# A change to a kernel

A Trainium2 kernel in Tile for eight cores. Each change is traced through the code before it is run; then its result is given, and at the end why.

## The inputs

From the reference program:

~~~python
D_MODEL = 1024
BATCH = 1
SEQ = 512
DEPTH = 2
HEAD_DIM = 64
BLOCK = 128
A_GROUPS = ((128, 1), (512, 4), (2048, 16))
A_HEADS = 8
A_TOTAL_HEADS = len(A_GROUPS) * A_HEADS
B_Q_HEADS = 8
B_KV_HEADS = 2
B_WINDOW = 128
C_HEADS = 8
C_Q_RANK = 256
C_KV_RANK = 128
C_NOPE = 64
C_ROPE = 32
C_V = 64
ROPE_BASE = 10000.0
REL_BUCKETS = 32
REL_MAX_DIST = 2048
N_REL_HEADS = A_TOTAL_HEADS + B_Q_HEADS
N_BRANCH = 3
BRANCH_WIDTH = 512
D_FF = 2816
CONV_WIDTH = 3
ALPHA = (2 * DEPTH) ** 0.25
BETA = (8 * DEPTH) ** -0.25
LN_EPS = 1e-5
RMS_EPS = 1e-6
NEG = -1e30
A_QKV_COLS = len(A_GROUPS) * 3 * A_HEADS * HEAD_DIM
B_Q_COLS = B_Q_HEADS * HEAD_DIM
B_KV_COLS = 2 * B_KV_HEADS * HEAD_DIM
C_DQ_COLS = C_Q_RANK
C_DKV_COLS = C_KV_RANK + C_ROPE
GATE_COLS = N_BRANCH * D_MODEL
D_IN = IN_SPLITS[-1] + GATE_COLS
kernel_name = "hybrid_dilated_swa_mla_convglu_block"
_drawn_inputs = setup_float32
def setup_float32(seed: int = 0) -> dict:
    key = jax.random.key(0)
    ks = jax.random.split(key, 20)
    f32 = jnp.float32
    nrm = lambda k, shape, scale: jax.random.normal(k, shape, f32) * scale
    return {
        'x': jax.random.normal(ks[0], (BATCH, SEQ, D_MODEL), f32),
        'rel_table': nrm(ks[1], (REL_BUCKETS, N_REL_HEADS), 0.2),
        'w_in': nrm(ks[2], (DEPTH, D_MODEL, D_IN), D_MODEL ** -0.5),
        'b_gate': nrm(ks[3], (DEPTH, GATE_COLS), 0.01),
        'sinks': nrm(ks[4], (DEPTH, B_Q_HEADS), 0.5),
        'q_norm_g': 1.0 + nrm(ks[5], (DEPTH, C_Q_RANK), 0.05),
        'kv_norm_g': 1.0 + nrm(ks[6], (DEPTH, C_KV_RANK), 0.05),
        'w_uq': nrm(ks[7], (DEPTH, C_Q_RANK, C_HEADS * (C_NOPE + C_ROPE)), C_Q_RANK ** -0.5),
        'w_ukv': nrm(ks[8], (DEPTH, C_KV_RANK, C_HEADS * (C_NOPE + C_V)), C_KV_RANK ** -0.5),
        'w_branch': nrm(ks[9], (DEPTH, N_BRANCH, BRANCH_WIDTH, D_MODEL), BRANCH_WIDTH ** -0.5 * BETA),
        'w_out': nrm(ks[10], (DEPTH, D_MODEL, D_MODEL), D_MODEL ** -0.5 * BETA),
        'ln1_g': 1.0 + nrm(ks[11], (DEPTH, D_MODEL), 0.05),
        'ln1_b': nrm(ks[12], (DEPTH, D_MODEL), 0.01),
        'w_ffn_up': nrm(ks[13], (DEPTH, D_MODEL, 2 * D_FF), D_MODEL ** -0.5),
        'conv_w': nrm(ks[14], (DEPTH, CONV_WIDTH, 2 * D_FF), CONV_WIDTH ** -0.5),
        'conv_b': nrm(ks[15], (DEPTH, 2 * D_FF), 0.01),
        'w_ffn_down': nrm(ks[16], (DEPTH, D_FF, D_MODEL), D_FF ** -0.5 * BETA),
        'ln2_g': 1.0 + nrm(ks[17], (DEPTH, D_MODEL), 0.05),
        'ln2_b': nrm(ks[18], (DEPTH, D_MODEL), 0.01),
    }
def setup_float32(seed=0):
    import zlib
    import numpy as np
    out = dict(_drawn_inputs(seed))
    spreads = {}
    factors = {'rel_table': 8.0,
     'b_gate': 8.0,
     'sinks': 8.0,
     'q_norm_g': 8.0,
     'kv_norm_g': 8.0,
     'w_uq': 2.96,
     'ln1_b': 3.887,
     'conv_b': 8.0,
     'ln2_b': 4.029}
    for name, (base, spread) in spreads.items():
        noise = np.random.default_rng([zlib.crc32(name.encode()), seed]).standard_normal(out[name].shape)
        drawn = base * np.exp(spread * noise) if base else spread * noise
        out[name] = __import__('jax').numpy.asarray(drawn.astype(out[name].dtype))
    for name, factor in factors.items():
        out[name] = (out[name] * factor).astype(out[name].dtype)
    return out
def setup_inputs():
    return {k: jnp.asarray(v).astype(jnp.bfloat16) for k, v in setup_float32(0).items()}
~~~

## The kernel

This version passes the check below. Parts that the changes do not touch are left out, as marked.

~~~python
import math
import ml_dtypes
import numpy as np
import concourse.bass as bass
from concourse import mybir
BF = mybir.dt.bfloat16
F32 = mybir.dt.float32
HF = mybir.dt.float16
A = mybir.AluOpType
AF = mybir.ActivationFunctionType
AX = mybir.AxisListType.X
G = [list(range(8))]
NEG = -1e30
ALPHA = 4.0 ** 0.25
# ... lines 15 to 18 left out
def _dbg(name, ap):
    pass
# ... lines 21 to 39 left out
def kernel(tc, ins, outs):
    nc = tc.nc
    bf = ml_dtypes.bfloat16
    pid = nc.partition_id()
    sync, vec, act, pool, pe = nc.sync, nc.vector, nc.scalar, nc.gpsimd, nc.tensor
# ... lines 45 to 52 left out
    L = oh_np.shape[1]
    causal_T = np.where(p[None, :] >= p[:, None], 0.0, NEG).astype(np.float32)
    causal_Q = causal_T.T.copy()
    cst_np = np.concatenate([ident_np, np.ones((128, 128), np.float32), perm_np.reshape(128, 512), causal_T, causal_Q,
# ... lines 57 to 65 left out
    rope_q = np.concatenate([np.ones((64, 512), np.float32), np.concatenate([cos, cos], 1).T, np.concatenate([-sin, sin], 1).T], 0)
    rope_q_d = nc.inline_tensor(np.ascontiguousarray(rope_q), name="cst_rq")
    mask4_np = (p[:, None] % 4 == np.arange(4)[None, :]).astype(np.float32) / 16
    mask4_d = nc.inline_tensor(mask4_np, name="cst_m4")
    scratch = nc.dram_tensor("toep", [128, L], BF)
    with tc.sbuf_pool(name="cst", bufs=1) as cp, tc.sbuf_pool(name="wgt", bufs=1) as wp, \
            tc.sbuf_pool(name="sb", bufs=1) as sb, tc.psum_pool(name="ps", bufs=1) as pp:
# ... lines 73 to 78 stand in the diff
        cst = cp.tile([128, cst_np.shape[1]], BF, name="cst")
        sync.dma_start(out=cst[:, 0:256], in_=cst_d[:, 0:256])
        ident = cst[:, 0:128]
        ones = cst[:, 128:256]
        perm = cst[:, 256:768].rearrange("p (b i) -> p b i", b=4)
        cauT = cst[:, 768:896]
        cauQ = cst[:, 896:1024]
        negt = cst[:, 1024:1152]
# ... lines 87 to 93 stand in the diff
        def ld(**kw):
            d = sync.dma_start(**kw)
            if turn[0] is not None:
                after(d, turn[0])
        def load_c(l):
            t = wp.tile([128, 8, 416], BF, name="w_c")
            src = ins["w_in"][l, :, 5376:5792].rearrange("(k p) n -> p k n", p=128)
            for h in range(2):
                ld(out=t[:, 4 * h:4 * h + 4, :], in_=src[:, 4 * h:4 * h + 4, :])
            return t
        def load_in(l):
            src = ins["w_in"][l].rearrange("(k p) n -> p k n", p=128)
            a = lambda g, w: g * 1536 + w * 512 + pid * 64
            bq = 4608 + pid * 64
            bk = 5120 + (pid // 4) * 64
            bv = 5248 + (pid // 4) * 64
# ... lines 110 to 117 left out
        def load_gate(l):
            src = ins["w_in"][l].rearrange("(k p) n -> p k n", p=128)
# ... lines 120 to 125 left out
        def load_cu(l):
            wuq = wp.tile([128, 2, 128], BF, name="w_uq")
            ld(out=wuq[:, :, 0:96], in_=ins["w_uq"][l].rearrange("(k p) n -> p k n", p=128)[:, :, bass.ds(pid * 96, 96)])
            wukv = wp.tile([128, 128], BF, name="w_ukv")
            ld(out=wukv[:], in_=ins["w_ukv"][l][:, bass.ds(pid * 128, 128)])
            return wuq, wukv
        def load_br(l):
            wb = wp.tile([128, 3, 8, 128], BF, name="w_br")
            src = ins["w_branch"][l].rearrange("b (h d) n -> d b h n", d=64)
# ... lines 135 to 137 left out
            wo = wp.tile([128, 8, 128], BF, name="w_o")
            ld(out=wo[:], in_=ins["w_out"][l].rearrange("(k p) n -> p k n", p=128)[:, :, bass.ds(pid * 128, 128)])
            return wb, wo
        def load_ff(l):
            wu = wp.tile([128, 8, 704], BF, name="w_u")
            src = ins["w_ffn_up"][l].rearrange("(k p) n -> p k n", p=128)
            for h in range(2):
                ld(out=wu[:, :, 352 * h:352 * h + 352], in_=src[:, :, bass.ds(pid * 352 + 2816 * h, 352)])
            wd = wp.tile([128, 3, 1024], BF, name="w_d")
# ... lines 147 to 155 left out
        ropek = cp.tile([64, 64], F32, name="ropek")
# ... lines 157 to 161 left out
        w_c = load_c(0)
        sync.dma_start(out=cst[:, 256:1280], in_=cst_d[:, 256:1280])
        w_t = load_in(0)
# ... lines 165 to 173 left out
        nhalf = cp.tile([128, 4], F32, name="nhalf")
# ... lines 175 to 178 left out
        w_g = load_gate(0)
# ... lines 180 to 186 left out
        for l in range(2):
            for h in range(2):
                off = pid * 352 + 2816 * h
# ... lines 190 to 194 left out
        xT = sb.tile([128, 8, 512], HF, name="xT", tag="xT")
# ... lines 196 to 204 left out
        xres = sb.tile([128, 512], F32, name="xres", tag="xres")
        pool.tensor_copy(xres[:], xT[:, bass.ds(pid, 1), :].rearrange("p o t -> p (o t)"))
        rtb = cp.tile([33, 4, 128], BF, name="rtb")
        vec.tensor_copy(rtb[:], rt[:].unsqueeze(2).to_broadcast([33, 4, 128]))
        tv = cp.tile([128, L], BF, name="tv")
        for g in range(4):
            o0, o1 = int(oh_off[g]), int(oh_off[g + 1])
            ps = psum("ps_tv", "g")
# ... lines 213 to 217 left out
        for g in range(4):
            t = cp.tile([128, widths[g]], BF, name=f"bT{g}")
            src = bass.AP(scratch[:, :].tensor, int(oh_off[g]) + 127, [[L - 1, 128], [1, widths[g]]])
            pool.dma_start(out=t[:], in_=src)
            bT.append(t)
        pm = cp.tile([128, 70], F32, name="pm")
# ... lines 224 to 234 stand in the diff
            vec.tensor_copy(pmc[:], ps[:, 0:48])
            vec.tensor_scalar(pmch[:], ps[:, 0:48], 0.5, None, op0=A.mult)
        col = lambda i: pm[:, i:i + 1]
        bQ = []
        def build_bq():
            for g in range(4):
                wide = widths[g] == 256
                t = cp.tile([128, 512 if wide else 128], BF, name=f"bQ{g}")
                ps = psum("ps_bq", "g")
                pe.matmul(ps[:, 0:128], lhsT=bT[g][:, 0:128], rhs=ident, start=True, stop=True)
                if wide:
                    pe.matmul(ps[:, 128:256], lhsT=bT[g][:, 128:256], rhs=ident, start=True, stop=True)
# ... lines 247 to 253 left out
        v0b = cp.tile([128, 4, 2, 65], HF, name="v0b")
        v12 = cp.tile([128, 4, 2, 65], HF, name="v12")
        vC = cp.tile([128, 4, 65], HF, name="vC")
        vec.memset(v0b[:], 1.0)
        vec.memset(v12[:], 1.0)
# ... lines 259 to 274 stand in the diff
            pool.tensor_copy(wuq[:, :, 96:112], wuq[:, :, 80:96])
            pool.tensor_copy(wuq[:, :, 112:128], wuq[:, :, 64:80])
            with tc.collective(replica_groups=G, shared_outs=[ev_c[:]] + [o[:] for o in oev], sems=4, stream="att") as cc:
                s_c, s_o = cc.sems[0], cc.sems[1:]
# ... lines 279 to 306 stand in the diff
                act.copy(chl[:, 0, :], cn[:])
                vec.tensor_tensor(chl[:, 1, :], cn[:], chl[:, 0, :], op=A.subtract)
                ps = psum("ps_ct", "o")
                for j in range(8):
                    pe.matmul(ps[:, 64 * j:64 * j + 64], lhsT=chl[:, j // 4, 128 * (j % 4):128 * (j % 4) + 128], rhs=ident[0:64, 0:64],
                              start=(j == 0), stop=(j == 7), skip_group_check=True)
                vec.tensor_copy(csend[:].rearrange("p a b -> p (a b)"), ps[:])
                inc = cc.remote_dma_broadcast_einops(ev_c[:], csend[:], remote_sem=s_c, repeat="R p a b -> S p a R b")
                cc.wait_inc(s_c, inc, acquire=[ev_c[:]])
                _dbg(f"csend{l}", csend)
                qk = []
                for j in range(4):
# ... lines 319 to 328 stand in the diff
                    qk.append(t)
                q01, k01, q2b, k2b = qk
                xr = xT[:].rearrange("p k (i r) -> p k r i", r=4)
                ps = psum("ps_v", "g")
# ... lines 333 to 346 stand in the diff
                mod4 = lambda t, lo: t[lo:lo + 64, :].rearrange("p (i r) -> p r i", r=4)
                def s_band(q, k, lo, bq, name):
                    out = []
                    for hb in range(2):
                        ps = psum(name)
                        bias = bq[:] if hb == 0 else bq[:, 256:512].unsqueeze(1).to_broadcast([128, 2, 256])
                        pe.matmul(ps[:], lhsT=ident, rhs=bias, start=True, stop=False, skip_group_check=True)
                        for u in range(2):
                            qb = 2 * hb + u
                            lt = q[lo:lo + 64, 128 * qb:128 * qb + 128]
                            if qb == 0:
                                pe.matmul(ps[:, 128:256], lhsT=lt, rhs=k[lo:lo + 64, 0:128], start=False, stop=True, skip_group_check=True)
                            else:
                                pe.matmul(ps[:, 256 * u:256 * u + 256], lhsT=lt, rhs=k[lo:lo + 64, 128 * qb - 128:128 * qb + 128],
                                          start=False, stop=True, skip_group_check=True)
# ... lines 362 to 404 left out
                rq = sb.tile([128, 512], F32, name="rq")
# ... lines 406 to 454 left out
                def shift_a(o, kb, w):
                    o = o.rearrange("p (i r) -> p r i", r=4)
                    for r in range(4):
                        pe.matmul(o[:, r, :], lhsT=stat_bc(nA, r), rhs=id16[:, 32 * kb:32 * kb + w // 4], start=False, stop=True, skip_group_check=True)
                def shift_b(o, kb, w):
                    for u in range(w // 128):
                        pe.matmul(o[:, 128 * u:128 * u + 128], lhsT=stat_bc(mBb, kb + u), rhs=id16, start=False, stop=True, skip_group_check=True)
                if l:
                    nxt(first_p)
                p1 = p_dil(q01, k01, 64, bT[1], nA, "pt1")
                p2 = p_dil(q2b, k2b, 0, bT[2], nA, "pt2")
                p0 = p_band(q01, k01, 0, bT[0], shift_a, "pt0")
                pB = p_band(q2b, k2b, 64, bT[3], shift_b, "ptB")
                th = []
# ... lines 469 to 478 stand in the diff
                    if extra is not None:
                        vec.tensor_tensor(rl[:], po[:, :, 64], extra[:], op=A.add)
                        vec.reciprocal(rl[:], rl[:])
                    else:
                        vec.reciprocal(rl[:], po[:, :, 64])
                    on = sb.tile([128, 4, 64], HF, name=f"on{b}")
                    vec.tensor_tensor(on[:], po[:, :, 0:64], bcast(rl[:], 64), op=A.mult)
                    pt = psum("ps_ot")
                    if mod:
                        for r in range(4):
                            for h in range(2):
                                pe.matmul(pt[64 * h:64 * h + 64, 0:256].rearrange("p (i r) -> p r i", r=4)[:, r, :], lhsT=on[:, r, :],
                                          rhs=ident[:, 64 * h:64 * h + 64], start=(r == 0), stop=True, skip_group_check=True)
                    else:
                        for tb in range(4):
                            h, c = tb // 2, 128 * (tb % 2)
                            pe.matmul(pt[64 * h:64 * h + 64, c:c + 128], lhsT=on[:, tb, :], rhs=ident, start=(tb % 2 == 0), stop=True, skip_group_check=True)
                    vec.tensor_copy(osend[b][:], pt[:, 0:256])
                    inc = cc.remote_dma_broadcast_einops(oev[b][:], osend[b][:], remote_sem=s_o[b], repeat="R p f -> S p R f")
                    cc.wait_inc(s_o[b], inc, acquire=[oev[b][:]])
# ... lines 499 to 521 left out
                for qbs in ((3,), (0, 2), (1,)):
                    ps = psum("ps_sc")
                    off = 0
# ... lines 525 to 529 left out
                    off = 0
# ... lines 531 to 537 left out
                for kbs in ((0,), (1, 3), (2,)):
                    ps = psum("ps_pc")
                    t = sb.tile([128, 512], HF, name=f"pC{kbs[0]}")
                    off = 0
                    for i, kb in enumerate(kbs):
                        n = 512 - 128 * kb
                        for i2, (kk, qq) in enumerate(((kC, qC), (kCl, qC), (kC, qCl))):
                            pe.matmul(ps[:, off:off + n], lhsT=kk[:, 128 * kb:128 * kb + 128], rhs=qq[:, 128 * kb:512],
                                      start=(i == 0 and i2 == 0), stop=False, skip_group_check=True)
                        pe.matmul(ps[:, off:off + 128], lhsT=ident, rhs=cauT, start=False, stop=False, skip_group_check=True)
                        for qb in range(kb, 4):
                            c = off + 128 * (qb - kb)
                            pe.matmul(ps[:, c:c + 128], lhsT=stat_bc(nC, qb), rhs=id16, start=False, stop=True, skip_group_check=True)
                        pC[kb] = t[:, off:off + n]
                        off += n
                    act.activation(t[:, 0:off], ps[:, 0:off], AF.Exp, scale=C_SCALE)
                ps = psum("ps_o", "o")
                po = ps[:, 0:260].rearrange("p (b e) -> p b e", b=4)
                for qb in range(4):
                    for kb in range(qb + 1):
# ... lines 558 to 563 stand in the diff
                for R in range(8):
                    for h in range(2):
                        pe.matmul(pss[h][:, 0:256], lhsT=wb[64 * h:64 * h + 64, b, R, :], rhs=oev[b][64 * h:64 * h + 64, R, :],
                                  start=(R == 0), stop=(R == 7))
                t = sb.tile([128, 512], HF, name=f"prod{b}")
                for h in range(2):
                    vec.scalar_tensor_tensor(t[:, 256 * h:256 * h + 256], th[b][:, 256 * h:256 * h + 256], 1.0, pss[h][:, 0:256], op0=A.add, op1=A.mult)
# ... lines 571 to 577 stand in the diff
                    sl = slice(256 * h, 256 * h + 256)
                    vec.tensor_tensor(ms[:, sl], pr_[2][:, sl], pr_[1][:, sl], op=A.add)
# ... lines 580 to 638 stand in the diff
                    sl = slice(256 * h, 256 * h + 256)
                    for m in range(8):
                        ps = psum("ps_d")
                        for j in range(3):
                            pe.matmul(ps[:, 0:256], lhsT=wd[0:ms_[j], j, 128 * m:128 * m + 128], rhs=hT[j][0:ms_[j], sl], start=(j == 0), stop=(j == 2))
                        if m % 2:
                            vec.tensor_copy(P[h][:, m, :], ps[:, 0:256])
                        else:
# ... lines 647 to 727 stand in the diff
            if W1:
# ... lines 729 to 752 stand in the diff
~~~

## The check

Each version is built for the chip and then run in the instruction-level simulator with its race detector on. The run must end, and the outputs must be finite and agree with the reference within bounds. A version can fail by a data race, a semaphore race, a deadlock, NaN or inf, wrong values, a read of memory that it has not written, or a refusal by the build. The simulator fills memory that was never written with NaN and refuses most reads of bytes that still belong to an earlier tile. Tile gives a tile its slot at its first write; tiles of one tag take their slots in the order in which the code first writes them, while other ready work may be reordered; a deadlock over slots is found when the kernel is built.

## Change 1, to the kernel above

~~~diff
--- before.py
+++ after.py
@@ -73,6 +73,8 @@
         BUFS = {"a": 5, "o": 1, "g": 2}
         def psum(name, tag="a"):
             return pp.tile([128, 512], F32, name=name, tag=tag, bufs=BUFS[tag])
+        def bcast(ap2, n):
+            return ap2.unsqueeze(2).to_broadcast([ap2.shape[0], ap2.shape[1], n])
         def after(dma, ins):
             tc.add_manual_dep(dma.ins, ins.ins.name,
                               mybir.DependencyInfo(mybir.DependencyClass.Sync, mybir.DependencyReason.DATA), reason="load turn")
@@ -87,7 +89,7 @@
         id16 = cst[:, 1152:1280]
         inv_n = cp.tile([128, 1], BF, name="inv_n")[:]
         vec.memset(inv_n, 1.0 / 1024.0)
-        xnat = sb.tile([128, 4, 1024], BF, name="xnat", tag="P")
+        xnat = sb.tile([128, 4, 1024], BF, name="xnat", tag="ev")
         for tb in range(4):
             sync.dma_start(out=xnat[:, tb, :], in_=ins["x"][0, 128 * tb:128 * tb + 128, :])
         turn = [None]
@@ -224,11 +226,38 @@
         pmc = cp.tile([128, 48], F32, name="pmc")
         pmh = cp.tile([128, 6], F32, name="pmh")
         pmch = cp.tile([128, 48], F32, name="pmch")
+        pmb = cp.tile([128, 64], BF, name="pmb")
+        vgb = cp.tile([128, 2, 16, 2], BF, name="vgb")
+        dgc, dgL = {}, {}
+        gbrow = cp.tile([2, 1024], BF, name="gbrow")
+        sync.dma_start(out=gbrow[0:1, :], in_=ins["ln2_g"][1].unsqueeze(0))
+        sync.dma_start(out=gbrow[1:2, :], in_=ins["ln2_b"][1].unsqueeze(0))
+        def diag(eng, l, hf):
+            if l not in dgc:
+                dgc[l] = cp.tile([128, 2, 9, 128], HF, name="dgc")
+            c0 = 12 * (2 * l + hf)
+            eng.tensor_tensor(dgc[l][:, hf, :, :], ident.unsqueeze(1).to_broadcast([128, 9, 128]),
+                              bcast((pmch if hf else pmc)[:, c0:c0 + 9], 128), op=A.mult)
+        def scale_w(eng, dst, src, gi, k0, k1):
+            n = src.shape[2]
+            eng.tensor_tensor(dst[:, k0:k1, :], src[:, k0:k1, :], bcast(pmb[:, gi + k0:gi + k1], n), op=A.mult)
+        def corr_rows(dst, l, which, parts):
+            ps = psum("ps_cr", "g")
+            off = 0
+            for w, c0, c1 in parts:
+                for k in range(8):
+                    pe.matmul(ps[0:2, off:off + c1 - c0], lhsT=vgb[:, which, 8 * l + k, :], rhs=w[:, k, c0:c1],
+                              start=(k == 0), stop=(k == 7), skip_group_check=True)
+                off += c1 - c0
+            act.copy(dst, ps[0:2, 0:off])
         def params_a():
             ps = psum("ps_pm", "g")
             pe.matmul(ps[:, 0:70], lhsT=prA[:], rhs=ident[0:70, 0:70], start=True, stop=True)
             vec.tensor_copy(pm[:], ps[:, 0:70])
             vec.tensor_scalar(pmh[:], ps[:, 64:70], 0.5, None, op0=A.mult)
+            vec.tensor_copy(pmb[:], ps[:, 0:64])
+            vec.tensor_copy(vgb[:, :, :, 0], pmb[:].rearrange("p (w s k) -> p w s k", w=2, s=2)[:, :, 0, :])
+            vec.tensor_copy(vgb[:, :, :, 1], pmb[:].rearrange("p (w s k) -> p w s k", w=2, s=2)[:, :, 1, :])
         def params_b():
             ps = psum("ps_pm", "g")
             pe.matmul(ps[:, 0:48], lhsT=prB[:], rhs=ident[0:48, 0:48], start=True, stop=True)
@@ -259,16 +288,18 @@
         vec.memset(vC[:], 1.0)
         cn = cp.tile([64, 512], F32, name="cn")
         vec.memset(cn[:], 0.0)
-        def bcast(ap2, n):
-            return ap2.unsqueeze(2).to_broadcast([ap2.shape[0], ap2.shape[1], n])
         def stat_bc(m, j):
             return m[:, j:j + 1].to_broadcast([128, 128])
-        def layer(l, xT, xres, W, nxt):
+        def layer(l, X, W, nxt):
             if l:
-                w_c, w_t, w_g, (wuq, wukv), (wb, wo) = (W[k_] for k_ in ("c", "t", "g", "cu", "br"))
+                w_c, w_t, w_g = W["cS"], W["tS"], W["gS"]
+                (wuq, wukv), (wb, wo) = W["cu"], W["br"]
+                xT, xres, rB, rst, msr = X["y"], X["xr"], X["rB"], X["rst"], X["msr"]
+                crow = W["crow"]
             else:
                 w_c, w_t, w_g, (wuq, wukv), (wb, wo), (wu, wd) = W
-            ev_c = sb.tile([128, 8, 8, 64], HF, name="ev_c")
+                xT, xres = X
+            ev_c = sb.tile([128, 8, 8, 64], HF, name="ev_c", tag="ev")
             oev = [sb.tile([128, 8, 256], HF, name=f"oev{b}") for b in range(3)]
             osend = [sb.tile([128, 256], HF, name=f"osend{b}") for b in range(3)]
             csend = sb.tile([128, 8, 64], HF, name="csend")
@@ -279,28 +310,59 @@
                 xo = sb.tile([128, 8, 64], HF, name="xo")
                 pc = psum("ps_c", "o")
                 pst_ = [psum("ps_t") for _ in range(4)] if l else [None] * 4
-                def mm_t(j, k):
-                    pe.matmul(pst_[j][:], lhsT=w_t[j][:, k, :], rhs=xT[:, k, :], start=(k == 0), stop=(k == 7))
-                for k in range(8):
-                    (pool if l else vec).tensor_copy(xo[:, k, :], xT[:, k, bass.ds(pid * 64, 64)])
-                    pe.matmul(pc[0:64, 0:416], lhsT=xo[:, k, :], rhs=w_c[:, k, :], start=(k == 0), stop=(k == 7))
-                    if l:
+                if l:
+                    for h in range(2):
+                        if h:
+                            vec.tensor_copy(xo[:], xT[:, :, bass.ds(pid * 64, 64)])
+                            own = sb.tile([2, 64], HF, name="own")
+                            vec.tensor_copy(own[:], msr[:, bass.ds(pid * 64, 64)])
+                            rown = sb.tile([1, 64], HF, name="rown")
+                            vec.tensor_copy(rown[:], rB[0:1, bass.ds(pid * 64, 64)])
+                            for k in range(8):
+                                pe.matmul(pc[0:64, 0:416], lhsT=xo[:, k, :], rhs=w_c[:, k, :], start=(k == 0), stop=False, skip_group_check=True)
+                            pe.matmul(pc[0:64, 0:416], lhsT=own[:], rhs=crow[:, 0:416], start=False, stop=True, skip_group_check=True)
+                            prm = psum("ps_rm", "g")
+                            pe.matmul(prm[0:64, 4:5], lhsT=rown[:], rhs=ones[0:1, 0:1], start=True, stop=True, skip_group_check=True)
+                            for r in range(4):
+                                pe.matmul(prm[:, r:r + 1], lhsT=rB[0:1, :].rearrange("p (i r) -> p r i", r=4)[:, r, :], rhs=ones[0:1, 0:1],
+                                          start=False, stop=True, skip_group_check=True)
+                            rm = sb.tile([128, 4], F32, name="rm")
+                            rc = sb.tile([64, 2], F32, name="rc")
+                            vec.tensor_copy(rc[:, 0:1], prm[0:64, 4:5])
+                            vec.tensor_copy(rm[:], prm[:, 0:4])
+                            vec.tensor_tensor(rc[:, 1:2], rc[:, 0:1], rc[:, 0:1], op=A.mult)
+                            rk = sb.tile([64, 64], F32, name="rk")
+                            vec.tensor_scalar(rk[:], ropek[:], rc[:, 0:1], None, op0=A.mult)
                         for j in range(4):
-                            mm_t(j, k)
+                            for k in range(8):
+                                pe.matmul(pst_[j][:, 256 * h:256 * h + 256], lhsT=w_t[j][:, k, :], rhs=xT[:, k, 256 * h:256 * h + 256],
+                                          start=(k == 0 and h == 0), stop=False, skip_group_check=True)
+                    for j in range(4):
+                        pe.matmul(pst_[j][:], lhsT=crow[:, 416 + 128 * j:544 + 128 * j], rhs=msr[:], start=False, stop=True, skip_group_check=True)
+                else:
+                    rk = ropek
+                    for k in range(8):
+                        vec.tensor_copy(xo[:, k, :], xT[:, k, bass.ds(pid * 64, 64)])
+                        pe.matmul(pc[0:64, 0:416], lhsT=xo[:, k, :], rhs=w_c[:, k, :], start=(k == 0), stop=(k == 7))
                 ps = pc
                 ss = sb.tile([64, 2], F32, name="c_ss")
                 junk = sb.tile([64, 256], BF, name="c_junk")
                 act.activation(junk[:], ps[0:64, 0:256], AF.Square, scale=1.0 / 16.0, accum_out=ss[:, 0:1])
                 act.activation(junk[:, 0:128], ps[0:64, 256:384], AF.Square, scale=128.0 ** -0.5, accum_out=ss[:, 1:2])
                 rs = sb.tile([64, 2], F32, name="c_rs")
-                vec.tensor_scalar(ss[:], ss[:], 1e-6, None, op0=A.add)
+                if l:
+                    vec.tensor_scalar(ss[:], ss[:], rc[:, 1:2], 1e-6, op0=A.mult, op1=A.add)
+                else:
+                    vec.tensor_scalar(ss[:], ss[:], 1e-6, None, op0=A.add)
                 pool.tensor_tensor(rs[:], ss[:], nhalf[0:64, 0:2], op=A.pow)
+                if l:
+                    vec.tensor_scalar(rs[:], rs[:], rc[:, 0:1], None, op0=A.mult)
                 vec.scalar_tensor_tensor(cn[:, 0:256], ps[0:64, 0:256], rs[:, 0:1], gqk[:, l, 0:256], op0=A.mult, op1=A.mult)
                 vec.scalar_tensor_tensor(cn[:, 256:384], ps[0:64, 256:384], rs[:, 1:2], gqk[:, l, 256:384], op0=A.mult, op1=A.mult)
                 kr = sb.tile([64, 2, 32], F32, name="c_kr")
-                vec.tensor_tensor(kr[:, 0, :], ps[0:64, 384:416], ropek[:, 0:32], op=A.mult)
-                vec.tensor_tensor(kr[:, 1, 0:16], ps[0:64, 400:416], ropek[:, 32:48], op=A.mult)
-                vec.tensor_tensor(kr[:, 1, 16:32], ps[0:64, 384:400], ropek[:, 48:64], op=A.mult)
+                vec.tensor_tensor(kr[:, 0, :], ps[0:64, 384:416], rk[:, 0:32], op=A.mult)
+                vec.tensor_tensor(kr[:, 1, 0:16], ps[0:64, 400:416], rk[:, 32:48], op=A.mult)
+                vec.tensor_tensor(kr[:, 1, 16:32], ps[0:64, 384:400], rk[:, 48:64], op=A.mult)
                 vec.tensor_tensor(cn[:, 448:480], kr[:, 0, :], kr[:, 1, :], op=A.add)
                 vec.tensor_copy(cn[:, 480:512], cn[:, 448:480])
                 chl = sb.tile([64, 2, 512], HF, name="chl")
@@ -319,10 +381,12 @@
                     if not l:
                         pst_[j] = psum("ps_t")
                         for k in range(8):
-                            mm_t(j, k)
+                            pe.matmul(pst_[j][:], lhsT=w_t[j][:, k, :], rhs=xT[:, k, :], start=(k == 0), stop=(k == 7))
                     ps = pst_[j]
                     t = sb.tile([128, 512], HF, name=f"qk{j}")
-                    if j % 2 == 0:
+                    if l:
+                        vec.scalar_tensor_tensor(t[:], ps[:], 1.0 if j % 2 else 0.125, rB[:], op0=A.mult, op1=A.mult)
+                    elif j % 2 == 0:
                         act.activation(t[:], ps[:], AF.Copy, scale=0.125)
                     else:
                         vec.tensor_copy(t[:], ps[:])
@@ -333,14 +397,27 @@
                 for tb in range(4):
                     for k in range(8):
                         pe.matmul(ps[:, 128 * tb:128 * tb + 128], lhsT=xT[:, k, 128 * tb:128 * tb + 128], rhs=w_t[4][:, k, :],
-                                  start=(k == 0), stop=(k == 7))
-                vec.tensor_copy(v0b[:, :, :, 0:64], ps[:].rearrange("p (t w d) -> p t w d", t=4, w=2))
+                                  start=(k == 0), stop=(k == 7 and not l))
+                    if l:
+                        pe.matmul(ps[:, 128 * tb:128 * tb + 128], lhsT=msr[:, 128 * tb:128 * tb + 128], rhs=crow[:, 928:1056], start=False, stop=True)
+                vps = ps[:].rearrange("p (t w d) -> p t w d", t=4, w=2)
+                if l:
+                    vec.tensor_tensor(v0b[:, :, :, 0:64], vps, rst[:].unsqueeze(2).unsqueeze(3).to_broadcast([128, 4, 2, 64]), op=A.mult)
+                else:
+                    vec.tensor_copy(v0b[:, :, :, 0:64], vps)
                 ps = psum("ps_v", "g")
                 for r in range(4):
                     for k in range(8):
                         pe.matmul(ps[:, 128 * r:128 * r + 128], lhsT=xr[:, k, r, :], rhs=w_t[5][:, k, :],
-                                  start=(k == 0), stop=(k == 7))
-                act.copy(v12[:, :, :, 0:64], ps[:].rearrange("p (t w d) -> p t w d", t=4, w=2))
+                                  start=(k == 0), stop=(k == 7 and not l))
+                    if l:
+                        pe.matmul(ps[:, 128 * r:128 * r + 128], lhsT=msr[:].rearrange("p (i r) -> p r i", r=4)[:, r, :], rhs=crow[:, 1056:1184],
+                                  start=False, stop=True)
+                vps = ps[:].rearrange("p (t w d) -> p t w d", t=4, w=2)
+                if l:
+                    vec.tensor_tensor(v12[:, :, :, 0:64], vps, rm[:].unsqueeze(2).unsqueeze(3).to_broadcast([128, 4, 2, 64]), op=A.mult)
+                else:
+                    act.copy(v12[:, :, :, 0:64], vps)
                 if not l:
                     build_bq()
                     params_a()
@@ -469,10 +546,28 @@
                 for b in range(3):
                     ps = psum("ps_g", "g")
                     for k in range(8):
-                        pe.matmul(ps[:], lhsT=w_g[b][:, k, :], rhs=xT[:, k, :], start=(k == 0), stop=(k == 7))
+                        pe.matmul(ps[:], lhsT=w_g[b][:, k, :], rhs=xT[:, k, :], start=(k == 0), stop=(k == 7 and not l))
                     t = sb.tile([128, 512], HF, name=f"th{b}")
-                    act.activation(t[:], ps[:], AF.Tanh, scale=0.5, bias=pmh[:, 3 * l + b:3 * l + b + 1])
+                    gsrc = ps
+                    if l:
+                        pe.matmul(ps[:], lhsT=crow[:, 1184 + 128 * b:1312 + 128 * b], rhs=msr[:], start=False, stop=True)
+                        gsrc = t
+                        vec.tensor_tensor(t[:], ps[:], rB[:], op=A.mult)
+                    act.activation(t[:], gsrc[:], AF.Tanh, scale=0.5, bias=pmh[:, 3 * l + b:3 * l + b + 1])
                     th.append(t)
+                if l:
+                    wu, wd = W["ff"]
+                    diag(pool, 1, 0)
+                    diag(pool, 1, 1)
+                    dgL[0] = wp.tile([128, 8, 128], HF, name="dgL", tag="w_t0")
+                    pool.tensor_tensor(dgL[0][:], ident.unsqueeze(1).to_broadcast([128, 8, 128]), bcast(pmb[:, 40:48], 128), op=A.mult)
+                else:
+                    params_b()
+                    diag(pool, 0, 0)
+                    diag(vec, 0, 1)
+                wuS = wp.tile([128, 8, 704], HF, name="wuS")
+                for q_ in range(2):
+                    scale_w(pool, wuS, wu, 8 * l, 2 * q_, 2 * q_ + 2)
                 def finish(ps, extra, b, mod):
                     po = ps[:, 0:260].rearrange("p (b e) -> p b e", b=4)
                     rl = sb.tile([128, 4], F32, name=f"rl{b}")
@@ -558,6 +653,9 @@
                         c = 128 * (qb - kb)
                         pe.matmul(po[:, qb, :], lhsT=pC[kb][:, c:c + 128], rhs=vC[:, kb, :], start=(qb == 0 and kb == 0), stop=True, skip_group_check=True)
                 finish(ps, None, 2, False)
+            crow_u = wp.tile([2, 704], HF, name="crow_u")
+            for hf in range(2):
+                corr_rows(crow_u[:, 352 * hf:352 * hf + 352], l, 0, [(wu, 352 * hf, 352 * hf + 352)])
             pr_ = []
             for b in range(3):
                 pss = [psum("ps_b") for _ in range(2)]
@@ -571,7 +669,7 @@
                 if b == 1:
                     vec.tensor_tensor(t[:], t[:], pr_[0][:], op=A.add)
                 pr_.append(t)
-            mev = [sb.tile([128, 8, 256], HF, name=f"mev{h}") for h in range(2)]
+            mev = [sb.tile([128, 8, 256], HF, name=f"mev{h}", tag=f"md{h}") for h in range(2)]
             ms = sb.tile([128, 512], HF, name="ms")
             with tc.collective(replica_groups=G, shared_outs=[m[:] for m in mev], sems=2, stream="mrg") as cc:
                 for h in range(2):
@@ -580,59 +678,65 @@
                     inc = cc.remote_dma_broadcast_einops(mev[h][:], ms[:, sl], remote_sem=cc.sems[h], repeat="R p f -> S p R f")
                     cc.wait_inc(cc.sems[h], inc, acquire=[mev[h][:]])
             _dbg(f"ms{l}", ms)
+            for q_ in range(2):
+                scale_w(vec, wuS, wu, 8 * l, 4 + 2 * q_, 6 + 2 * q_)
             def mix(h, ps):
                 for k in range(8):
                     pe.matmul(ps[:, 0:256], lhsT=wo[:, k, :], rhs=mev[h][:, k, :], start=(k == 0), stop=(k == 7))
-            x1T, x1 = norm(l, 0, mix, xres, 2.0 * ALPHA, 4e-5)
-            _dbg(f"x1T{l}", x1T)
-            if l:
-                wu, wd = W["ff"]
+            N1 = norm(l, 0, mix, xres, 2.0 * ALPHA, 4e-5)
             ms_ = (128, 128, 96)
             hT = [sb.tile([128, 512], HF, name=f"hT{j}") for j in range(3)]
             up = {}
-            def mm_u(j, hf, k):
-                c0, m = 352 * hf + 128 * j, ms_[j]
-                return pe.matmul(up[j, hf][0:m, :], lhsT=wu[:, k, c0:c0 + m], rhs=x1T[:, k, :], start=(k == 0), stop=(k == 7))
-            def conv(j, hf, t, c0, c1):
-                m, ps, pc_ = ms_[j], up[j, hf], (pmch if hf else pmc)
-                cw = lambda tap: pc_[0:m, 12 * (2 * l + hf) + 3 * tap + j:12 * (2 * l + hf) + 3 * tap + j + 1]
-                act.activation(t[0:m, c0:c1], ps[0:m, c0:c1], AF.Identity, scale=cw(2), bias=cw(3))
-                for tap, d in ((1, 1), (0, 2)):
-                    a = max(c0, d)
-                    vec.scalar_tensor_tensor(t[0:m, a:c1], ps[0:m, a - d:c1 - d], cw(tap), t[0:m, a:c1], op0=A.mult, op1=A.add)
-            def glu(j, cv, c0, c1):
+            U = [sb.tile([128, 2, 514], HF, name=f"U{j}") for j in range(3)]
+            for u_ in U:
+                pool.memset(u_[:, :, 0:2], 0.0)
+            y1, rB1, msr1 = N1["y"], N1["rB"], N1["msr"]
+            def mains(j, h):
                 m = ms_[j]
-                tg = sb.tile([128, 512], HF, name="tg", tag=f"tg{j % 2}")
-                act.activation(tg[0:m, c0:c1], cv[0][0:m, c0:c1], AF.Tanh, scale=0.5)
-                vec.tensor_tensor(cv[1][0:m, c0:c1], cv[0][0:m, c0:c1], cv[1][0:m, c0:c1], op=A.mult)
-                vec.scalar_tensor_tensor(hT[j][0:m, c0:c1], tg[0:m, c0:c1], 1.0, cv[1][0:m, c0:c1], op0=A.add, op1=A.mult)
-            if not l:
-                params_b()
-            for hf in range(2):
-                up[0, hf] = psum("ps_u")
-            first_u = None
-            for k in range(8):
+                ps = up[j, h] = psum("ps_u")
+                first = None
                 for hf in range(2):
-                    i_ = mm_u(0, hf, k)
-                    first_u = first_u or i_
-            for j in (1, 2):
-                for hf in (1, 0):
-                    up[j, hf] = psum("ps_u")
+                    c0 = 352 * hf + 128 * j
                     for k in range(8):
-                        mm_u(j, hf, k)
-            for j in range(2):
-                cv = [sb.tile([128, 512], HF, name=f"cv{hf}", tag=f"cv{hf}{j}") for hf in range(2)]
+                        i_ = pe.matmul(ps[0:m, 256 * hf:256 * hf + 256], lhsT=wuS[:, k, c0:c0 + m], rhs=y1[:, k, 256 * h:256 * h + 256],
+                                       start=(hf == 0 and k == 0), stop=False, skip_group_check=True)
+                        first = first or i_
                 for hf in range(2):
-                    conv(j, hf, cv[hf], 0, 512)
-                glu(j, cv, 0, 512)
-            cv = [sb.tile([128, 512], HF, name=f"cv{hf}", tag=f"cv{hf}0") for hf in range(2)]
-            conv(2, 1, cv[1], 0, 512)
-            for h in range(2):
-                conv(2, 0, cv[0], 256 * h, 256 * h + 256)
-                glu(2, cv, 256 * h, 256 * h + 256)
+                    c0 = 352 * hf + 128 * j
+                    pe.matmul(ps[0:m, 256 * hf:256 * hf + 256], lhsT=crow_u[:, c0:c0 + m], rhs=msr1[:, 256 * h:256 * h + 256],
+                              start=False, stop=True, skip_group_check=True)
+                vec.tensor_tensor(U[j][0:m, :, 2 + 256 * h:258 + 256 * h], ps[0:m, :].rearrange("p (a t) -> p a t", a=2),
+                                  rB1[0:m, 256 * h:256 * h + 256].unsqueeze(1).to_broadcast([m, 2, 256]), op=A.mult)
+                return first
+            def conv_glu(j, h):
+                m = ms_[j]
+                ps = psum("ps_k", "g")
+                for hf in range(2):
+                    for tap in range(3):
+                        c0 = 256 * h + tap
+                        pe.matmul(ps[0:m, 256 * hf:256 * hf + 256], lhsT=dgc[l][0:m, hf, 3 * tap + j, 0:m], rhs=U[j][0:m, hf, c0:c0 + 256],
+                                  start=(hf == 0 and tap == 0), stop=(tap == 2), skip_group_check=True)
+                bg, bv = 24 * l + 9 + j, 24 * l + 21 + j
+                tg = sb.tile([128, 256], HF, name="tg", tag=f"tg{(j + h) % 2}")
+                gg = sb.tile([128, 256], HF, name="gg", tag=f"gg{(j + h) % 2}")
+                act.activation(tg[0:m, :], ps[0:m, 0:256], AF.Tanh, scale=0.5, bias=pmch[0:m, bg:bg + 1])
+                act.activation(gg[0:m, :], ps[0:m, 0:256], AF.Identity, bias=pmc[0:m, bg:bg + 1])
+                vec.scalar_tensor_tensor(gg[0:m, :], tg[0:m, :], 1.0, gg[0:m, :], op0=A.add, op1=A.mult)
+                vec.scalar_tensor_tensor(hT[j][0:m, 256 * h:256 * h + 256], ps[0:m, 256:512], pmch[0:m, bv:bv + 1], gg[0:m, :], op0=A.add, op1=A.mult)
+            for j in range(3):
+                mains(j, 0)
+            first_u = mains(0, 1)
+            conv_glu(0, 0)
+            mains(1, 1)
+            conv_glu(1, 0)
+            mains(2, 1)
+            for j, h in ((2, 0), (0, 1), (1, 1), (2, 1)):
+                conv_glu(j, h)
             if l == 0:
                 nxt(first_u)
-            dev = [sb.tile([128, 8, 256], HF, name=f"dev{h}") for h in range(2)]
+                for j in range(4):
+                    scale_w(pool, W1["tS"][j], W1["t"][j], 32, 0, 8)
+            dev = [sb.tile([128, 8, 256], HF, name=f"dev{h}", tag=f"md{h}") for h in range(2)]
             P = [sb.tile([128, 8, 256], HF, name=f"P{h}", tag=f"oev{h}") for h in range(2)]
             with tc.collective(replica_groups=G, shared_outs=[d[:] for d in dev], sems=2, stream="dwn") as cc:
                 for h in range(2):
@@ -647,81 +751,95 @@
                             act.copy(P[h][:, m, :], ps[:, 0:256])
                     inc = cc.remote_dma_broadcast_einops(dev[h][:], P[h][:], remote_sem=cc.sems[h], rearrange="R p S f -> S p R f")
                     cc.wait_inc(cc.sems[h], inc, acquire=[dev[h][:]])
+            if l == 0:
+                for h in range(2):
+                    scale_w(vec, W1["cS"], W1["c"], 32, 4 * h, 4 * h + 4)
+                for j in (4, 5):
+                    scale_w(vec, W1["tS"][j], W1["t"][j], 32, 0, 8)
+                cr = W1["crow"]
+                corr_rows(cr[:, 0:416], 0, 1, [(W1["c"], 0, 416)])
+                corr_rows(cr[:, 416:928], 0, 1, [(w, 0, 128) for w in W1["t"][0:4]])
+                corr_rows(cr[:, 928:1440], 0, 1, [(w, 0, 128) for w in W1["t"][4:6] + W1["g"][0:2]])
+                corr_rows(cr[:, 1440:1568], 0, 1, [(W1["g"][2], 0, 128)])
             def down(h, ps):
                 for k in range(8):
                     pe.matmul(ps[:, 0:256], lhsT=ident, rhs=dev[h][:, k, :], start=(k == 0), stop=(k == 7))
-            return norm(l, 1, down, x1, ALPHA, 1e-5)
+            N2 = norm(l, 1, down, N1["xr"], ALPHA, 1e-5)
+            if l == 0:
+                W1["gS"] = [sb.tile([128, 8, 128], HF, name=f"w_gS{b}", tag=f"U{b}") for b in range(3)]
+                for b in range(3):
+                    scale_w(pool, W1["gS"][b], W1["g"][b], 32, 0, 8)
+            return N2
         def norm(l, which, part, xres, alpha, eps):
-            yev = sb.tile([128, 8, 512], HF, name="yev")
-            stev = sb.tile([128, 8, 8], F32, name="stev")
+            last = l == 1 and which == 1
+            yev = sb.tile([128, 8, 512], HF, name=f"yev{which}", tag="xT" if which else "ev")
+            stev = [sb.tile([128, 8, 4], F32, name=f"stev{h}") for h in range(2)]
             yb = sb.tile([128, 512], HF, name="yb")
             sq = sb.tile([128, 512], BF, name="sq")
-            st = sb.tile([128, 8], F32, name="st")
-            def send_y(h):
-                sl = slice(256 * h, 256 * h + 256)
-                inc = cc.remote_dma_broadcast_einops(yev[:, :, sl], yb[:, sl], remote_sem=cc.sems[h], repeat="R p f -> S p R f")
-                cc.wait_inc(cc.sems[h], inc, acquire=[yev[:, :, sl]])
-            with tc.collective(replica_groups=G, shared_outs=[yev[:], stev[:]], sems=3, stream=f"ln{which}") as cc:
-                pst = psum("ps_st", "o")
+            with tc.collective(replica_groups=G, shared_outs=[yev[:], stev[0][:], stev[1][:]], sems=4, stream=f"ln{which}") as cc:
                 for h in range(2):
                     sl = slice(256 * h, 256 * h + 256)
                     ps = psum("ps_y")
                     part(h, ps)
                     vec.scalar_tensor_tensor(yb[:, sl], xres[:, sl], alpha, ps[:, 0:256], op0=A.mult, op1=A.add)
+                    inc = cc.remote_dma_broadcast_einops(yev[:, :, sl], yb[:, sl], remote_sem=cc.sems[h], repeat="R p f -> S p R f")
+                    cc.wait_inc(cc.sems[h], inc, acquire=[yev[:, :, sl]])
                     act.activation(sq[:, sl], yb[:, sl], AF.Square)
+                    pst = psum("ps_st", "o")
                     for u in range(2):
                         tb = 2 * h + u
-                        pe.matmul(pst[:, tb:tb + 1], lhsT=yb[:, 128 * tb:128 * tb + 128], rhs=inv_n, start=(tb == 0), stop=True, skip_group_check=True)
-                        pe.matmul(pst[:, 4 + tb:5 + tb], lhsT=sq[:, 128 * tb:128 * tb + 128], rhs=inv_n, start=False, stop=True, skip_group_check=True)
-                    if h == 0:
-                        send_y(0)
-                vec.tensor_copy(st[:], pst[:, 0:8])
-                inc = cc.remote_dma_broadcast_einops(stev[:], st[:], remote_sem=cc.sems[2], repeat="R p f -> S p R f")
-                cc.wait_inc(cc.sems[2], inc, acquire=[stev[:]])
-                send_y(1)
-            tot = sb.tile([128, 8], F32, name="tot")
-            vec.tensor_reduce(tot[:], stev[:].rearrange("p r c -> p c r"), axis=AX, op=A.add)
-            mu = sb.tile([128, 4], HF, name="mu")
-            vec.tensor_copy(mu[:], tot[:, 0:4])
-            var = sb.tile([128, 4], F32, name="var")
-            vec.tensor_tensor(var[:], tot[:, 0:4], tot[:, 0:4], op=A.mult)
-            vec.tensor_tensor(var[:], tot[:, 4:8], var[:], op=A.subtract)
-            vec.tensor_scalar(var[:], var[:], 0.0, eps, op0=A.max, op1=A.add)
-            rstd = sb.tile([128, 4], HF, name="rstd")
-            pool.tensor_tensor(rstd[:], var[:], nhalf[:], op=A.pow)
-            psM = psum("ps_bm", "g")
-            for j in range(4):
-                pe.matmul(psM[:, 128 * j:128 * j + 128], lhsT=stat_bc(mu, j), rhs=ident, start=(j == 0), stop=True, skip_group_check=True)
-            muB = sb.tile([128, 512], HF, name="muB")
-            act.copy(muB[:], psM[:])
-            psR = psum("ps_br", "g")
-            for j in range(4):
-                pe.matmul(psR[:, 128 * j:128 * j + 128], lhsT=stat_bc(rstd, j), rhs=ident, start=(j == 0), stop=True, skip_group_check=True)
-            rB = sb.tile([128, 512], HF, name="rB")
-            act.copy(rB[:, 0:256], psR[:, 0:256])
-            vec.tensor_copy(rB[:, 256:512], psR[:, 256:512])
-            last = l == 1 and which == 1
-            gi, bi = 32 * which + 8 * l, 32 * which + 16 + 8 * l
-            xo = sb.tile([128, 8, 512], HF, name="xn", tag="xT" if which else "x1T")
-            for k in range(8):
-                vec.tensor_tensor(yev[:, k, :], yev[:, k, :], muB[:], op=A.subtract)
-            for k in range(8):
-                vec.tensor_tensor(yev[:, k, :], yev[:, k, :], rB[:], op=A.mult)
-                if k % 3 == 2:
-                    vec.tensor_scalar(xo[:, k, :], yev[:, k, :], col(gi + k), col(bi + k), op0=A.mult, op1=A.add)
-                else:
-                    act.activation(xo[:, k, :], yev[:, k, :], AF.Identity, scale=col(gi + k), bias=col(bi + k))
+                        pe.matmul(pst[:, u:u + 1], lhsT=yb[:, 128 * tb:128 * tb + 128], rhs=inv_n, start=(u == 0), stop=True, skip_group_check=True)
+                    for u in range(2):
+                        tb = 2 * h + u
+                        pe.matmul(pst[:, 2 + u:3 + u], lhsT=sq[:, 128 * tb:128 * tb + 128], rhs=inv_n, start=False, stop=True, skip_group_check=True)
+                    st = sb.tile([128, 4], F32, name=f"st{h}")
+                    vec.tensor_copy(st[:], pst[:, 0:4])
+                    inc = cc.remote_dma_broadcast_einops(stev[h][:], st[:], remote_sem=cc.sems[2 + h], repeat="R p f -> S p R f")
+                    cc.wait_inc(cc.sems[2 + h], inc, acquire=[stev[h][:]])
+            rB = sb.tile([128, 512], HF, name=f"rB{which}")
+            nmuB = sb.tile([128, 512], HF, name="nmuB")
+            rst = sb.tile([128, 4], F32, name=f"rst{which}")
+            msr = sb.tile([2, 512], HF, name=f"msr{which}")
+            for h in range(2):
+                sl = slice(256 * h, 256 * h + 256)
+                tot = sb.tile([128, 4], F32, name=f"tot{h}")
+                vec.tensor_reduce(tot[:], stev[h][:].rearrange("p r c -> p c r"), axis=AX, op=A.add)
+                var = sb.tile([128, 2], F32, name=f"var{h}")
+                vec.tensor_tensor(var[:], tot[:, 0:2], tot[:, 0:2], op=A.mult)
+                vec.tensor_tensor(var[:], tot[:, 2:4], var[:], op=A.subtract)
+                vec.tensor_scalar(var[:], var[:], 0.0, eps, op0=A.max, op1=A.add)
+                msd = sb.tile([128, 2, 2], HF, name=f"msd{h}")
+                vec.tensor_scalar(msd[:, :, 0], tot[:, 0:2], -1.0, None, op0=A.mult)
+                rh = sb.tile([128, 2], HF, name=f"rh{h}")
+                pool.tensor_tensor(rh[:], var[:], nhalf[:, 0:2], op=A.pow)
+                vec.tensor_tensor(msd[:, :, 1], var[:], rh[:], op=A.mult)
+                vec.tensor_copy(rst[:, 2 * h:2 * h + 2], rh[:])
+                psr = psum("ps_row", "o")
+                for u in range(2):
+                    pe.matmul(psr[0:2, 128 * u:128 * u + 128], lhsT=msd[:, u, :], rhs=ident, start=(u == 0), stop=True, skip_group_check=True)
+                vec.tensor_copy(msr[:, sl], psr[0:2, 0:256])
+                if last:
+                    continue
+                psb = psum("ps_bm", "g")
+                for u in range(2):
+                    pe.matmul(psb[:, 128 * u:128 * u + 128], lhsT=stat_bc(rh, u), rhs=ident, start=(u == 0), stop=True, skip_group_check=True)
+                act.copy(rB[:, sl], psb[:, 0:256])
+                for u in range(2):
+                    pe.matmul(psb[:, 256 + 128 * u:384 + 128 * u], lhsT=msd[:, u, 0:1].to_broadcast([128, 128]), rhs=ident,
+                              start=False, stop=True, skip_group_check=True)
+                act.copy(nmuB[:, sl], psb[:, 256:512])
             xr = None
             if not last:
+                gi, bi = 32 * which + 8 * l, 32 * which + 16 + 8 * l
                 gb = sb.tile([128, 2], F32, name="gb")
                 pool.tensor_copy(gb[:, 0:1], pm[:, bass.ds(pid + gi, 1)])
                 pool.tensor_copy(gb[:, 1:2], pm[:, bass.ds(pid + bi, 1)])
                 xr = sb.tile([128, 512], F32, name="xr", tag="xres" if which else "x1r")
-                tt = sb.tile([128, 512], F32, name="xrt")
-                pool.tensor_tensor(tt[:], yb[:], muB[:], op=A.subtract)
+                tt = sb.tile([128, 512], F32, name="xrt", tag="rq")
+                pool.tensor_tensor(tt[:], yb[:], nmuB[:], op=A.add)
                 pool.tensor_tensor(tt[:], tt[:], rB[:], op=A.mult)
                 pool.tensor_scalar(xr[:], tt[:], gb[:, 0:1], gb[:, 1:2], op0=A.mult, op1=A.add)
-            return xo, xr
+            return dict(y=yev, xr=xr, rB=rB, rst=rst, msr=msr)
         W = (w_c, w_t, w_g, w_cu, w_br, w_ff)
         W1 = {}
         def load_mid(ins_):
@@ -729,24 +847,28 @@
                 return
             turn[0] = ins_
             W1["c"], W1["t"], W1["g"], W1["cu"], W1["br"] = load_c(1), load_in(1), load_gate(1), load_cu(1), load_br(1)
+            W1["cS"] = wp.tile([128, 8, 416], HF, name="w_cS")
+            W1["tS"] = [wp.tile([128, 8, 128], HF, name=f"w_tS{j}") for j in range(6)]
+            W1["crow"] = wp.tile([2, 1568], HF, name="crow")
         def load_late(ins_):
             if "ff" in W1:
                 return
             turn[0] = ins_
             W1["ff"] = load_ff(1)
-        xT, xres = layer(0, xT, xres, W, load_mid)
-        _dbg("x2T0", xT)
-        xT, xres = layer(1, xT, xres, W1, load_late)
-        _dbg("x2T1", xT)
-        on = sb.tile([128, 4, 1024], BF, name="xout", tag="P")
+        N = layer(0, (xT, xres), W, load_mid)
+        N = layer(1, N, W1, load_late)
+        on = sb.tile([128, 4, 1024], BF, name="xout", tag="ev")
         for tb in range(4):
             for hf in range(2):
                 ps = psum("ps_f")
                 for k in range(4):
-                    pe.matmul(ps[:, 128 * k:128 * k + 128], lhsT=xT[:, 4 * hf + k, 128 * tb:128 * tb + 128], rhs=ident,
-                              start=(k == 0), stop=True, skip_group_check=True)
+                    pe.matmul(ps[:, 128 * k:128 * k + 128], lhsT=N["y"][:, 4 * hf + k, 128 * tb:128 * tb + 128], rhs=dgL[0][:, 4 * hf + k, :],
+                              start=(k == 0), stop=False, skip_group_check=True)
+                pe.matmul(ps[:], lhsT=N["msr"][:, 128 * tb:128 * tb + 128], rhs=gbrow[:, 512 * hf:512 * hf + 512],
+                          start=False, stop=True, skip_group_check=True)
+                o_, r_ = on[:, tb, 512 * hf:512 * hf + 512], N["rst"][:, tb:tb + 1]
                 if hf:
-                    vec.tensor_copy(on[:, tb, 512 * hf:512 * hf + 512], ps[:])
+                    vec.tensor_scalar(o_, ps[:], r_, None, op0=A.mult)
                 else:
-                    act.copy(on[:, tb, 512 * hf:512 * hf + 512], ps[:])
+                    act.activation(o_, ps[:], AF.Copy, scale=r_)
             sync.dma_start(out=outs[0][0, 128 * tb:128 * tb + 128, :], in_=on[:, tb, :])
~~~

### Trace

1. The diff, hunk by hunk.
- `bcast` moves up; `xnat` goes to tag "ev".
- New `pmb`, `vgb`, `gbrow`, `dgc`; helpers `diag`, `scale_w`, `corr_rows` (PSUM tag "g"); `params_a` also fills `pmb` and `vgb`.
- `layer(l, X, W, nxt)`: layer 1 takes unnormalised `y`, `rB`, `rst`, `msr`, scaled weights and `crow`; `ev_c` goes to tag "ev".
- Layer-1 projections: four `pst_` banks filled by halves, a `crow` correction matmul, and new `own`, `rown`, `prm`, `rm`, `rc`, `rk`.
- q/k, v and gates gain a correction matmul and a scaling by `rB`, `rst` or `rm`.
- `dgL` on tag "w_t0"; `wuS`, `crow_u`; `mev`/`dev` share "md0"/"md1".
- FFN: `mains` and `conv_glu` with padded `U`, the convolution as diagonal matmuls.
- End of layer 0: `tS`, `cS`, `crow`, and `gS` on tags U0..U2.
- `norm`: statistics sent per half, no apply pass; returns a dict. The final output uses `dgL` and `gbrow`.

2. Algebra of the folding. `msr` row 0 is -mu and row 1 is var·rh = sd. `vgb[:, which, 8*l+k, :]` holds the g and b columns: `pmb` viewed "(w s k)" has w stride 32 and s stride 16, matching gi = 32·which + 8l and bi = gi + 16. So `crow` row 0 is g·W and row 1 is b·W, and rB·(gW·y - mu·gW + sd·bW) is the projection of the normalised value. The `crow` slices: 0:416 for c, 416:928 for four tiles, 928:1056 and 1056:1184 for tiles 4 and 5, 1184:1568 for the three gates. All are written by the four `corr_rows` calls, each at most 512 columns. These agree.

3. Can `corr_rows` lose sums? It starts each part at k==0, on the same quadrant. The earlier part is already complete, and the Trainium skill's PSUM page says `first_mm` clears bits, not data. Finished columns survive.

4. FFN indices. `mains(j,h)` writes U columns 2+256h to 258+256h; the pool memset writes 0:2. `conv_glu(j,0)` reads 0:258 over its three taps, and `conv_glu(j,1)` reads 256:514. Call order: mains(0,0), (1,0), (2,0), (0,1), then conv_glu(0,0), mains(1,1), and so on to conv_glu(2,1); each read follows its writer. Tap 0 is t-2, tap 2 is t, as in the removed `conv`. Bias columns 24l+9+j and 24l+21+j equal 12(2l)+9+j and 12(2l+1)+9+j. For j=2, m=96: every matmul in the bank covers the same three quadrants, so the one start covers them all.

5. Tags. "ev" is written in order xnat, ev_c, yev0, ev_c, yev0, xout; yev0 is last read by `mains(2,1)`, before the next ev_c in the code. "xT": xT, yev1 of layer 0, yev1 of layer 1; layer 1's gates read the second before the third arrives. `w_gS` on U0..U2 is read by layer-1 gates, ahead of the layer-1 `U` memset. `dgL` on "w_t0" depends on names in left-out `load_in` lines. No held slot waits on a later tile: layer 1 holds four of five "a" banks, one "o", and `prm` on "g" is released by its two copies.

6. New names and operands. `W["ff"]` is read after `nxt(first_p)` set it. `pmc`/`pmch` come from `params_b()`, called just before `diag` in layer 0. Pool ops (`diag`, `scale_w`, `dgL`) touch SBUF only. `vec.tensor_tensor` into U, v0b, v12 and t takes one PSUM input each. The final `act.activation(..., AF.Copy, scale=r_)` uses a [128,1] fp32 pointer, which ScalarE allows.

7. Space: additions and removals (x1T, one yev slot, dev slots, cv tiles) are both tens of KiB and the base is left out, so no total can be formed.

8. PSUM groups in the layer-1 head. `pc` starts at k==0 on partitions 0:64 and everything in it stays there. `pst_[j]` starts at k==0,h==0 with 128 partitions; half h=1 finds its bits clear and overwrites. Those are sound.

9. `prm` is different:
`pe.matmul(prm[0:64, 4:5], lhsT=rown[:], rhs=ones[0:1, 0:1], start=True, ...)`
then, for r in 0..3, `pe.matmul(prm[:, r:r + 1], lhsT=rB[0:1, :]..., start=False, ...)`.
`rown` is [1,64], so the starting matmul writes M=64. The zero region is the bank times the quadrants written, here partitions 0-63. The four later matmuls have a [1,128] stationary operand and write partitions 0-127. On 64-127 no matmul into this tile has cleared the bits. Is anything set there?

10. The preceding "g" tiles in writing order are the two `psb` of `norm(0, 1, ...)`, h=0 and h=1. With two "g" slots, `prm` inherits one of them whichever it is. Each `psb` begins with a 128-partition start and then writes columns 0:256 and 256:512 on all 128 partitions. So bits for columns 0..3 are set in quadrants 2 and 3. The skill's PSUM page says VectorE and ScalarE accesses do not alter them, so the copies into `rB` and `nmuB` change nothing.

11. By hand: r=0. Partitions 0-63, column 0: bit clear, overwrite with rstd(4i). Partitions 64-127: bit set, add to the stale `psb[:, 0]`, which is rstd of token 256h (h of the inherited bank). r=3 likewise adds rstd of token 256h+3. `vec.tensor_copy(rm[:], prm[:, 0:4])` thus yields about twice the right rstd for i=64..127, that is tokens 256..511. `rc` comes from column 4, partitions 0-63, and is right. `skip_group_check=True` on all these lines asks for the group not to be checked.

12. Consequence: `vec.tensor_tensor(v12[:, :, :, 0:64], vps, rm[:]...)` scales layer 1's dilated-group values for half the sequence by roughly two. These are finite numbers, feeding p1 and p2's outputs, branch 0, the merge and the final output. Later LayerNorms rescale whole rows only and do not undo a wrong mixture.

13. Form of failure. Written-bits being followed gives finite wrong sums. Should the accumulate count as a read of an earlier tile's bytes, it would be refused instead; the printed lines do not decide that, and the later copy reads bytes newly written by `prm`'s matmuls. NaN has no source, as the stale bytes are finite rstd values.

14. Weighing: the only fault found is `prm`'s start over 64 partitions followed by 128-partition accumulations. It happens on every schedule, since both candidate predecessors leave the bits set. The forecast is wrong values, with the refusal of stale bytes as the lesser alternative.

Verdict before the run: it gives wrong values (chance of passing: 6 in 100).

### Result

The version read memory that it had not written, or went out of bounds.

~~~text
concourse.bass_interp.WorkerFailure: Worker process crashed during simulation: 1 (exit code 1), 5 (exit code 1), 6 (exit code 1), 7 (exit code 1), 8 (exit code 1)
Worker 1 raised RuntimeError: Attempt to read data for psum tensor ps_rm_1708 (id: 119) accessed memory that's potentially conflicting with
- ps_bm_1600 (line 75, id: 111)
(The other workers' errors are in this exception's `raised`, and on stderr.)
~~~

## Trying a fix

Step 9 found it: `prm` (`ps_rm`) starts on 64 partitions, then accumulates over 128. The message is step 13's alternative: partitions 64-127 would add to `ps_bm_1600`, a `psb` of `norm`. A full-height matmul must carry the start; moving `rown` last supplies it.

~~~diff
--- before.py
+++ after.py
@@ -323,8 +323,8 @@
                             pe.matmul(pc[0:64, 0:416], lhsT=own[:], rhs=crow[:, 0:416], start=False, stop=True, skip_group_check=True)
                             prm = psum("ps_rm", "g")
-                            pe.matmul(prm[0:64, 4:5], lhsT=rown[:], rhs=ones[0:1, 0:1], start=True, stop=True, skip_group_check=True)
                             for r in range(4):
                                 pe.matmul(prm[:, r:r + 1], lhsT=rB[0:1, :].rearrange("p (i r) -> p r i", r=4)[:, r, :], rhs=ones[0:1, 0:1],
-                                          start=False, stop=True, skip_group_check=True)
+                                          start=(r == 0), stop=True, skip_group_check=True)
+                            pe.matmul(prm[0:64, 4:5], lhsT=rown[:], rhs=ones[0:1, 0:1], start=False, stop=True, skip_group_check=True)
                             rm = sb.tile([128, 4], F32, name="rm")
                             rc = sb.tile([64, 2], F32, name="rc")
~~~

The r = 0 matmul writes 128 partitions, so its start clears all four quadrants. Columns 1 to 3 and column 4 on partitions 0-63 then find clear bits and overwrite. The other printed groups start on every quadrant they later use. No tile or space is added. A second fault behind the first is possible, in the reused "ev" and U slots or in the tolerance of the folded fp16 sums, but nothing printed shows one. A pass is likely. Chance of passing: 82 in 100.

The patched version passed the check.

The pass confirms that `prm`'s start was the fault that stopped the run; the patched version was not run on a chip. The patch cures it and gives up nothing of the change: the same five matmuls run, reordered, with the start moved to r = 0. The cause's "must carry the start" is too strong: zeroing `prm` with `vec.memset` and starting none of them is another mend by the skill's PSUM page, untried here.

## Why change 1 failed

The deciding rule is the Trainium skill's, on its PSUM page: the clear covers only written quadrants, and a set bit means add. An add reads its destination, which here still belonged to the earlier tile. Before the change these lines did not exist, and `v12` was a plain `act.copy` with no scaling. A chip would be harmed too: silently wrong `rm` on partitions 64-127 (not run).

The trace in hindsight. Steps 9 to 11 found the lines, the inherited bank and the arithmetic correctly. Step 13 names both outcomes and leaves the choice open. Step 14 went wrong in the ranking: it forecasts wrong values and makes the refusal the lesser alternative. Step 13's remark that the later copy reads newly written bytes is true, but it does not clear the accumulating matmul.

The check's own text points to the refusal: the simulator "refuses most reads of bytes that still belong to an earlier tile". It does not say that an accumulate counts as a read; the message and the pass of the patched version bear that out. Step 11 itself says that the r=0 matmul must "add to the stale `psb[:, 0]`", and that comes before the copy into `rm` and before any output could be compared. The finite result in step 12 describes what a chip would compute, not what this check meets first.

To carry over. When several matmuls share a PSUM bank, check that every quadrant written without start was first cleared by a start into the same tile, by one matmul or by several, or that the written region was zeroed first. In this checker, an accumulate onto bits left by an earlier tile counts as a read of that tile's bytes, before any wrong value appears.
